# A change to a kernel

A Trainium2 kernel in Tile. Each change is traced through the code before it is run; then its result is given, and at the end why.

## The inputs

From the reference program:

~~~python
D_MODEL = 1024
BATCH = 1
SEQ = 512
DEPTH = 2
CHUNK = 64
QBLOCK = 128
N_A = DEPTH // 2
N_B = DEPTH - N_A
FOX_HEADS = 16
FOX_HEAD_DIM = 64
FOX_WIDTH = FOX_HEADS * FOX_HEAD_DIM
MLA_HEADS = 16
MLA_NOPE = 128
MLA_ROPE = 64
MLA_V = 128
KV_LORA = 256
Q_LORA = 768
ROPE_THETA = 10000.0
D_FF = 2816
CONV_W = 3
EPS = 1e-6
kernel_name = 'hybrid_fox_mla_yoco_convffn'
_drawn_inputs = setup_inputs
def setup_inputs(seed: int = 0) -> dict:
    key = jax.random.key(seed)
    ks = jax.random.split(key, 24)
    f32 = jnp.float32
    res = (2.0 * DEPTH) ** -0.5
    def nrm(k, shape, scale):
        return jax.random.normal(k, shape, f32) * scale
    def gain(k, shape):
        return 1.0 + 0.02 * jax.random.normal(k, shape, f32)
    w_fox_in = jnp.concatenate([
        nrm(ks[2], (N_A, D_MODEL, 3 * FOX_WIDTH), D_MODEL ** -0.5),
        nrm(ks[3], (N_A, D_MODEL, FOX_HEADS), 0.1 * D_MODEL ** -0.5)], axis=-1)
    return {
        'x': jax.random.normal(ks[0], (BATCH, SEQ, D_MODEL), f32),
        'fox_norm': gain(ks[1], (N_A, D_MODEL)),
        'w_fox_in': w_fox_in,
        'b_fox_f': jax.random.uniform(ks[4], (N_A, FOX_HEADS), f32, 1.0, 6.0),
        'w_fox_out': nrm(ks[5], (N_A, FOX_WIDTH, D_MODEL), FOX_WIDTH ** -0.5 * res),
        'kv_in_norm': gain(ks[6], (D_MODEL,)),
        'w_dkv': nrm(ks[7], (D_MODEL, KV_LORA + MLA_ROPE), D_MODEL ** -0.5),
        'kv_norm': gain(ks[8], (KV_LORA,)),
        'w_uk': nrm(ks[9], (KV_LORA, MLA_HEADS * MLA_NOPE), KV_LORA ** -0.5),
        'w_uv': nrm(ks[10], (KV_LORA, MLA_HEADS * MLA_V), KV_LORA ** -0.5),
        'mla_norm': gain(ks[11], (N_B, D_MODEL)),
        'w_dq': nrm(ks[12], (N_B, D_MODEL, Q_LORA), D_MODEL ** -0.5),
        'q_norm': gain(ks[13], (N_B, Q_LORA)),
        'w_uq': nrm(ks[14], (N_B, Q_LORA, MLA_HEADS * (MLA_NOPE + MLA_ROPE)), Q_LORA ** -0.5),
        'w_mla_out': nrm(ks[15], (N_B, MLA_HEADS * MLA_V, D_MODEL), (MLA_HEADS * MLA_V) ** -0.5 * res),
        'ffn_norm': gain(ks[16], (DEPTH, D_MODEL)),
        'w_ffn_in': nrm(ks[17], (DEPTH, D_MODEL, 2 * D_FF), D_MODEL ** -0.5),
        'ffn_conv_w': nrm(ks[18], (DEPTH, CONV_W, 2 * D_FF), CONV_W ** -0.5),
        'ffn_conv_b': nrm(ks[19], (DEPTH, 2 * D_FF), 0.01),
        'w_ffn_out': nrm(ks[20], (DEPTH, D_FF, D_MODEL), D_FF ** -0.5 * res),
        'final_norm': gain(ks[21], (D_MODEL,)),
    }
def setup_inputs(seed=0):
    import zlib
    import numpy as np
    out = dict(_drawn_inputs(seed))
    spreads = {}
    factors = {'fox_norm': 8.0,
     'kv_in_norm': 8.0,
     'kv_norm': 8.0,
     'mla_norm': 8.0,
     'q_norm': 8.0,
     'ffn_norm': 4.981,
     'ffn_conv_b': 8.0,
     'final_norm': 2.744}
    for name, (base, spread) in spreads.items():
        noise = np.random.default_rng([zlib.crc32(name.encode()), seed]).standard_normal(out[name].shape)
        drawn = base * np.exp(spread * noise) if base else spread * noise
        out[name] = __import__('jax').numpy.asarray(drawn.astype(out[name].dtype))
    for name, factor in factors.items():
        out[name] = (out[name] * factor).astype(out[name].dtype)
    return out
~~~

## The kernel

This version passes the check below.

~~~python
from contextlib import ExitStack
import concourse.bass as bass
import concourse.tile as tile
from concourse import mybir
from concourse._compat import with_exitstack
F32 = mybir.dt.float32
F32R = mybir.dt.float32r
AF = mybir.ActivationFunctionType
ALU = mybir.AluOpType
AX = mybir.AxisListType
PSUM = bass.MemoryType.PSUM
DRAM = bass.MemoryType.DRAM
P = 128
S = 512
NT = S // P
D = 1024
KD = D // P
DEPTH = 2
FH, FD = 16, 64
MH, MN, MR, MV = 16, 128, 64, 128
KVL, QL = 256, 768
KQ = QL // P
KL = KVL // P
DFF = 2816
KF = DFF // P
EPS = 1e-6
NEG = -1e38
BIG = 3e38
FSCALE = FD ** -0.5
MSCALE = (MN + MR) ** -0.5
G_FOX, G_FFN, G_KVIN, G_MLA, G_KV, G_Q, G_FIN, G_N = 0, 8, 24, 32, 40, 42, 48, 56
C_ID, C_MF, C_MM, C_COS, C_SIN, C_U, C_N = 0, 128, 640, 1152, 1664, 2176, 2688
R2 = 4
VCH = (0, 384, 768, 1040)
FOX_FILL = {12: (4, (0,) * 4), 13: ((0, 0, 1, 1), (1,) * 4), 14: ((0, 1, 2, 2), (2,) * 4), 15: ((2,), (3,) * 7)}
MLA_FILL = {13: ((), ((0, 6),)), 14: (((0, 6),), ((0, 2), (1, 1))), 15: (((0, 1), (1, 2)), ((1, 5),))}
FIN_POOL = (6, 7)
@with_exitstack
def tile_kernel(ctx, tc, xT_d, gains_d, bf_d, const_d, conv_d, wv_d, wq_d, wk_d, wfo_d,
                wdq_d, wdkv_d, wuqn_d, wuqr_d, wuk_d, wuv_d, wmo_d, wfi_d, wfu_d, out_d):
    nc = tc.nc
    v, a, g, pe = nc.vector, nc.scalar, nc.gpsimd, nc.tensor
    sp = ctx.enter_context(tc.tile_pool(name="sp", bufs=1))
    cp = ctx.enter_context(tc.tile_pool(name="cp", bufs=1))
    wp = ctx.enter_context(tc.tile_pool(name="wp", bufs=2))
    bp = ctx.enter_context(tc.tile_pool(name="bp", bufs=3))
    ps = ctx.enter_context(tc.tile_pool(name="ps", bufs=3, space=PSUM))
    dp = ctx.enter_context(tc.tile_pool(name="dp", bufs=1, space=DRAM))
    cnt = [0]
    def T(pool, shape, dt, tag, bufs=None):
        cnt[0] += 1
        kw = {} if bufs is None else {"bufs": bufs}
        return pool.tile(shape, dt, tag=tag, name=f"{tag}_{cnt[0]}", **kw)
    def acc():
        return T(ps, [P, 512], F32, "acc", 3)
    def att():
        return T(ps, [P, 512], F32, "att", 5)
    def r2():
        return T(cp, [P, 512], F32, "r2", R2)
    def big(k, name):
        return T(bp, [P, 8, 2, S], F32R, "big", 3)[:, :k]
    def f(ap):
        return ap.bitcast(F32)
    def mm3(out, w, x, start, stop):
        (wh, wl), (xh, xl) = w, x
        pe.matmul(out, wh, xh, start=start, stop=False)
        pe.matmul(out, wh, xl, start=False, stop=False)
        pe.matmul(out, wl, xh, start=False, stop=stop)
    def load_w(src, shape, gain=None, eng=None, into=None, pieces=1):
        n = 1
        for s in shape[1:]:
            n *= s
        raw = T(wp, [P, 1024], F32, "raw", 3)[:, :n]
        cuts = [slice(i * n // pieces, (i + 1) * n // pieces) for i in range(pieces)]
        for c in cuts:
            nc.sync.dma_start(raw[:, c], src[:, c])
        if gain is not None:
            k, c = gain
            r3 = raw.rearrange("p (k c) -> p k c", c=n // k)
            g.tensor_tensor(out=r3, in0=r3, in1=c.unsqueeze(2).to_broadcast([P, k, n // k]), op=ALU.mult)
        if into is None:
            into = T(wp, [P, 1024], F32R, "whi", 2), T(wp, [P, 1024], F32R, "wlo", 2)
        hi, lo = (t[:, :n] for t in into)
        for c in cuts:
            a.copy(hi[:, c], raw[:, c])
            (eng or v).tensor_tensor(out=lo[:, c], in0=raw[:, c], in1=f(hi[:, c]), op=ALU.subtract)
        names = " ".join(f"d{i}" for i in range(len(shape) - 1))
        kw = {f"d{i}": shape[i + 1] for i in range(len(shape) - 1)}
        pat = f"p ({names}) -> p {names}"
        return hi.rearrange(pat, **kw), lo.rearrange(pat, **kw)
    gains = sp.tile([P, G_N], F32, name="gains")
    nc.scalar.dma_start(gains, gains_d)
    def gain(base, k):
        return gains[:, base + k:base + k + 1]
    xT = cp.tile([P, KD, S], F32, name="xT")
    idf = cp.tile([P, P], F32, name="idf")
    nc.gpsimd.dma_start(idf, const_d[:, C_ID:C_ID + P])
    small = sp.tile([P, 8], F32, name="small")
    ones, mhalf, warm = small[:, 0:2], small[:, 2:2 + NT], small[:, 6:8]
    v.memset(ones, 1.0)
    ones_r = cp.tile([P, P], F32R, name="ones_r")
    v.memset(f(ones_r), 1.0)
    v.memset(mhalf, -0.5)
    a.activation(warm, ones, AF.Ln)
    class Squares:
        def __init__(self):
            self.sum = None
        def add(self, x_ap, eng, adder=None):
            sq = r2()
            if eng is a:
                a.activation(sq, x_ap, AF.Square)
            else:
                eng.tensor_tensor(out=sq, in0=x_ap, in1=x_ap, op=ALU.mult)
            if self.sum is None:
                self.sum = sq
            else:
                (adder or g).tensor_tensor(out=self.sum, in0=self.sum, in1=sq, op=ALU.add)
    def rstd_of(parts_, n, tiles=range(NT), pt=None):
        pt = att() if pt is None else pt
        m = len(tiles)
        for j, t_ in enumerate(parts_):
            for c, i in enumerate(tiles):
                pe.matmul(pt[:, 2 * c:2 * c + 2], t_[:, i * P:(i + 1) * P], ones, start=(j + c == 0),
                          stop=(j == len(parts_) - 1 and c == m - 1))
        r = T(sp, [P, NT], F32, "rstd", 2)[:, :m]
        v.tensor_scalar(out=r, in0=pt[:, 0:2 * m].rearrange("p (t two) -> p t two", two=2)[:, :, 0],
                        scalar1=1.0 / n, scalar2=EPS, op0=ALU.mult, op1=ALU.add)
        g.tensor_tensor(out=r, in0=r, in1=mhalf[:, :m], op=ALU.pow)
        return r
    def bcast_ps(r, m=NT):
        two = T(sp, [P, 2, NT], F32R, "two", 2)
        rh, rl = two[:, 0, :m], f(two[:, 1, :m])
        v.tensor_copy(rh, r)
        v.tensor_tensor(out=rl, in0=r, in1=f(rh), op=ALU.subtract)
        pt = att()[:, :m * P]
        for j, part in enumerate((f(rh), rl)):
            d = T(cp, [P, 512], F32R, "r2", R2)[:, :m * P]
            for i in range(m):
                v.tensor_scalar(out=d[:, i * P:(i + 1) * P], in0=idf, scalar1=part[:, i:i + 1], scalar2=None, op0=ALU.mult)
            pe.matmul(pt, ones_r, d, start=(j == 0), stop=(j == 1))
        return pt
    def bcast(r, R=None):
        pt = bcast_ps(r)
        if R is None:
            R = T(cp, [P, S], F32, "R", 1)
        a.copy(R, pt)
        return R
    def split_x(dst, k, src, gn):
        if gn is None:
            a.copy(dst[:, k, 0, :], src)
            v.tensor_tensor(out=dst[:, k, 1, :], in0=src, in1=f(dst[:, k, 0, :]), op=ALU.subtract)
        else:
            a.activation(dst[:, k, 0, :], src, AF.Copy, scale=gn)
            v.scalar_tensor_tensor(out=dst[:, k, 1, :], in0=src, scalar=gn, in1=f(dst[:, k, 0, :]),
                                   op0=ALU.mult, op1=ALU.subtract)
    def parts(t, k, sl=slice(None)):
        return t[:, k, 0, sl], t[:, k, 1, sl]
    def attn_scores(p_pool, passes, mask):
        nm = T(p_pool, [P, NT], F32, "nm", 2)
        l = T(p_pool, [P, NT], F32, "l", 2)
        rl = T(p_pool, [P, 16], F32, "rl", 2)[:, :NT]
        es, pts = [], [att() for _ in range(NT)]
        for i, j, first, last, lt, rt in passes():
            pe.matmul(pts[i][:, :(i + 1) * P], lt, rt, start=first, stop=last)
        for i in range(NT):
            n = (i + 1) * P
            e = T(p_pool, [P, n], F32, f"e{i}", 2)
            v.tensor_tensor_reduce(out=e, in0=pts[i][:, :n], in1=mask[:, S - n:], scale=-1.0, scalar=BIG,
                                   op0=ALU.add, op1=ALU.min, accum_out=nm[:, i:i + 1])
            es.append(e)
        def softmax():
            for i in range(NT):
                a.activation(es[i], es[i], AF.Exp, scale=-1.0, bias=nm[:, i:i + 1], accum_out=l[:, i:i + 1])
            v.reciprocal(rl, l)
            for i in range(NT):
                v.tensor_scalar(out=es[i], in0=es[i], scalar1=rl[:, i:i + 1], scalar2=None, op0=ALU.mult)
        return es, softmax
    def by_tile(of, order=None):
        every = [of(i, (i + 1) * P) for i in range(NT)]
        m = len(every[0])
        for js in (order or (range(m),)):
            for i in range(NT):
                for j in js:
                    yield (i, j, j == 0, j == m - 1, *every[i][j])
    def attn_pT(p_pool, es):
        out = []
        for j in range(NT):
            w = S - j * P
            pt = att()
            for i in range(j, NT):
                pe.transpose(out=pt[:, (i - j) * P:(i - j + 1) * P], in_=es[i][:, j * P:(j + 1) * P], identity=idf)
            hi = T(p_pool, [P, w], F32R, f"pth{j}", 1)
            lo = T(p_pool, [P, w], F32R, f"ptl{j}", 1)
            a.copy(hi, pt[:, :w])
            v.tensor_tensor(out=lo, in0=pt[:, :w], in1=f(hi), op=ALU.subtract)
            out.append((hi, lo))
        return out
    def out_tile(pt, loads, nk, src):
        k = 0
        for load, kn in loads:
            wh, wl = load()
            for kk in range(kn):
                mm3(pt, (wh[:, kk, :], wl[:, kk, :]), src(k), k == 0, k == nk - 1)
                k += 1
                yield
    def out_proj(tile_of, gbase):
        xs = big(KD, "xs")
        squares = Squares()
        for d in range(KD):
            pt, steps = tile_of(d)
            for _ in steps:
                pass
            v.tensor_tensor(out=xT[:, d, :], in0=pt, in1=xT[:, d, :], op=ALU.add)
            split_x(xs, d, xT[:, d, :], None if gbase is None else gain(gbase, d))
            squares.add(xT[:, d, :], a if d == KD - 1 else g)
        return xs, squares
    class Rstd:
        def __init__(self, squares):
            self.squares, self.step, self.R, self.todo = squares, 0, None, []
        def after(self, evacuate):
            if self.R is None:
                self.todo.append(evacuate)
                if self.step == 0:
                    self.r = rstd_of([self.squares.sum], D)
                else:
                    self.R = bcast(self.r)
                    for e in self.todo:
                        e(self.R)
                self.step += 1
            else:
                evacuate(self.R)
    def ffn(layer, xs, squares, gbase):
        with tc.tile_pool(name=f"ffn{layer}", bufs=1, reuse_waits="tile") as fp:
            conv = T(fp, [P, 192], F32, "conv", 1)[:, :KF * 8].rearrange("p (j b c) -> p j b c", b=2, c=4)
            nc.gpsimd.dma_start(conv, conv_d[layer])
            act = [big(8, "act0"), big(8, "act1"), T(fp, [P, KF - 16, 2, S], F32R, "act2", 1)]
            rstd = Rstd(squares)
            cs = {}
            def evacuate(j, b, pt, R):
                u = T(fp, [P, S], F32, "u", 3)
                v.tensor_tensor(out=u, in0=pt, in1=R, op=ALU.mult)
                cw = conv[:, j, b, :]
                c = cs[b] = T(fp, [P, S], F32, f"c{b}", 2)
                a.activation(c, u, AF.Identity, scale=cw[:, 2:3], bias=cw[:, 3:4])
                for s in (1, 2):
                    v.scalar_tensor_tensor(out=c[:, s:], in0=u[:, :S - s], scalar=cw[:, 2 - s:3 - s],
                                           in1=c[:, s:], op0=ALU.mult, op1=ALU.add)
                if b == 1:
                    sg = T(fp, [P, S], F32, "sg", 2)
                    a.activation(sg, cs[0], AF.Silu)
                    v.tensor_tensor(out=sg, in0=sg, in1=cs[1], op=ALU.mult)
                    split_x(act[j // 8], j % 8, sg, None)
            for j in range(KF):
                for b in range(2):
                    wh, wl = load_w(wfi_d[layer, j, b], [P, KD, P])
                    pt = acc()
                    for k in range(KD):
                        mm3(pt, (wh[:, k, :], wl[:, k, :]), parts(xs, k), k == 0, k == KD - 1)
                    rstd.after(lambda R, j=j, b=b, pt=pt: evacuate(j, b, pt, R))
            chunks = ((0, 8), (8, 8), (16, 6))
            def load(d, c):
                k0, kn = chunks[c]
                return load_w(wfu_d[layer, d, :, k0 * P:(k0 + kn) * P], [P, kn, P])
            def src(k):
                return parts(act[k // 8], k % 8)
            def tile_of(d):
                pt = acc()
                return pt, out_tile(pt, [(lambda c=c: load(d, c), chunks[c][1]) for c in range(3)], KF, src)
            if layer < DEPTH - 1:
                return out_proj(tile_of, gbase)
            squares = Squares()
            for d in range(KD - 1):
                pt, steps = tile_of(d)
                for _ in steps:
                    pass
                v.tensor_tensor(out=xT[:, d, :], in0=pt, in1=xT[:, d, :], op=ALU.add)
                squares.add(xT[:, d, :], g)
            d, H = KD - 1, S // 2
            pts = [acc()[:, :H] for _ in range(2)]
            tail = r2()
            def half(c, w, h, k0=0, k1=8):
                for kk in range(k0, min(k1, chunks[c][1])):
                    k = chunks[c][0] + kk
                    xh, xl = src(k)
                    sl = slice(h * H, (h + 1) * H)
                    mm3(pts[h], (w[0][:, kk, :], w[1][:, kk, :]), (xh[:, sl], xl[:, sl]), k == 0, k == KF - 1)
            def add(h):
                sl = slice(h * H, (h + 1) * H)
                v.tensor_tensor(out=xT[:, d, sl], in0=pts[h], in1=xT[:, d, sl], op=ALU.add)
                a.activation(tail[:, sl], xT[:, d, sl], AF.Square)
            def factors(h):
                return rstd_of([squares.sum, tail], D, tiles=range(h * NT // 2, (h + 1) * NT // 2))
            def spread(r):
                R = bcast_ps(r, NT // 2)
                Rs = r2()[:, :H]
                a.copy(Rs, R)
                return R, Rs
            def finish(h, R, Rs):
                sl = slice(h * H, (h + 1) * H)
                for i in range(0, KD, 2):
                    o = T(fp, [P, 2, H], F32, "o", 6)
                    for e in range(2):
                        if i + e in FIN_POOL:
                            g.tensor_tensor(out=o[:, e, :], in0=xT[:, i + e, sl], in1=Rs, op=ALU.mult)
                            a.activation(o[:, e, :], o[:, e, :], AF.Copy, scale=gain(G_FIN, i + e))
                        else:
                            v.scalar_tensor_tensor(out=o[:, e, :], in0=xT[:, i + e, sl], scalar=gain(G_FIN, i + e),
                                                   in1=R, op0=ALU.mult, op1=ALU.mult)
                    nc.sync.dma_start(out_d[i:i + 2, :, sl].rearrange("d p t -> p d t"), o)
            w = load(d, 0)
            half(0, w, 0)
            half(0, w, 1)
            ws = [load(d, c) for c in (1, 2)]
            half(1, ws[0], 0)
            half(2, ws[1], 0)
            add(0)
            half(1, ws[0], 1, 0, 4)
            r = factors(0)
            half(1, ws[0], 1, 4, 8)
            half(2, ws[1], 1, 0, 1)
            R = spread(r)
            half(2, ws[1], 1, 1, 6)
            add(1)
            r = factors(1)
            finish(0, *R)
            finish(1, *spread(r))
    with tc.tile_pool(name="fx", bufs=1, reuse_waits="tile") as fp:
        mask = T(fp, [P, S], F32, "mask", 1)
        bfb = T(fp, [P, 64], F32, "bfb", 1)[:, :FH]
        nc.gpsimd.dma_start(bfb, bf_d)
        xraw = big(KD, "xraw")
        V = T(bp, [P, NT, FH, 2 * FD], F32R, "big", 3)
        squares = Squares()
        def load_v(c, kp):
            if c == 2:
                nc.sync.dma_start(xT[:, 2 * kp, :], xT_d[2 * kp])
            w = load_w(wv_d[c][kp], [P, 2, VCH[c + 1] - VCH[c]], pieces=2 if (c, kp) == (2, 0) else 1)
            if c == 2:
                nc.sync.dma_start(xT[:, 2 * kp + 1, :], xT_d[2 * kp + 1])
            return w
        def mm_v(c, kp, w, pts):
            n = VCH[c + 1] - VCH[c]
            for kk in range(2):
                k = 2 * kp + kk
                if c == 2:
                    split_x(xraw, k, xT[:, k, :], gain(G_FOX, k))
                for t in range(NT):
                    xh, xl = parts(xraw, k, slice(t * P, (t + 1) * P))
                    o = pts[t][:, :n]
                    pe.matmul(o, xh, w[0][:, kk, :], start=(k == 0), stop=False)
                    pe.matmul(o, xh, w[1][:, kk, :], start=False, stop=False)
                    pe.matmul(o, xl, w[0][:, kk, :], start=False, stop=(k == KD - 1))
            if c == 2:
                for kk in range(2):
                    squares.add(xT[:, 2 * kp + kk, :], v if kk else a)
        def split_v(c, pts, rs):
            h0, h1 = VCH[c] // FD, min(VCH[c + 1], D) // FD
            for t in range(NT):
                vs = pts[t][:, :(h1 - h0) * FD].rearrange("p (h d) -> p h d", d=FD)
                vh = V[:, t, h0:h1, 0:FD]
                a.activation(vh, vs, AF.Copy, scale=rs[:, t:t + 1])
                v.scalar_tensor_tensor(out=V[:, t, h0:h1, FD:2 * FD], in0=vs, scalar=rs[:, t:t + 1], in1=f(vh),
                                       op0=ALU.mult, op1=ALU.subtract)
        def forget(pts, rs):
            z = T(fp, [P, NT, FH], F32, "z", 1)
            zn = T(fp, [P, NT, FH], F32, "zn", 1)
            for t in range(NT):
                v.scalar_tensor_tensor(out=z[:, t, :], in0=pts[t][:, D - VCH[2]:VCH[3] - VCH[2]],
                                       scalar=rs[:, t:t + 1], in1=bfb, op0=ALU.mult, op1=ALU.add)
            v.tensor_scalar(out=zn, in0=z, scalar1=-1.0, scalar2=None, op0=ALU.mult)
            v.tensor_tensor(out=zn, in0=z, in1=zn, op=ALU.max)
            v.tensor_scalar(out=z, in0=z, scalar1=0.0, scalar2=None, op0=ALU.min)
            a.activation(zn, zn, AF.Exp, scale=-1.0)
            a.activation(zn, zn, AF.Ln, bias=1.0)
            return z, zn
        cum_d = dp.tile([2, FH, 4, S], F32R, name="cum_d")
        def cumulate(z, zn):
            v.tensor_tensor(out=z, in0=z, in1=zn, op=ALU.subtract)
            cps = att()
            for t in range(NT):
                pe.matmul(cps[0:FH, t * P:S], z[:, t, :], U[:, 0:S - t * P], start=(t == 0), stop=(t == NT - 1))
            chi = T(fp, [P, S], F32R, "ptl0", 1)[0:FH]
            clo = T(fp, [P, S], F32R, "m1", 2)[0:FH]
            a.copy(chi, cps[0:FH, :])
            v.tensor_tensor(out=clo, in0=cps[0:FH, :], in1=f(chi), op=ALU.subtract)
            for r, src in ((0, chi), (1, clo)):
                nc.gpsimd.dma_start(cum_d[0, :, r, :], src)
                neg = T(fp, [P, S], F32R, "m2", 2)[0:FH]
                v.tensor_scalar(out=neg, in0=f(src), scalar1=-1.0, scalar2=None, op0=ALU.mult)
                nc.gpsimd.dma_start(cum_d[1, :, 2 + r, :], neg)
        def normalise(ks):
            for k in ks:
                t_ = r2()
                v.tensor_tensor(out=t_, in0=xT[:, k, :], in1=R, op=ALU.mult)
                split_x(xn, k, t_, gain(G_FOX, k))
        steps = [(c, kp) for c in (2, 0, 1) for kp in range(KD // 2)]
        w = load_v(*steps[0])
        U = T(fp, [P, S], F32, "e3", 2)
        nc.gpsimd.dma_start(U, const_d[:, C_U:C_U + S])
        nc.gpsimd.dma_start(mask, const_d[:, C_MF:C_MF + S])
        cst = T(fp, [P, S], F32R, "pth0", 1)[0:FH]
        v.memset(cst.bitcast(F32), 1.0)
        for r in (2, 3):
            nc.gpsimd.dma_start(cum_d[0, :, r, :], cst)
            nc.gpsimd.dma_start(cum_d[1, :, r - 2, :], cst)
        for i, (c, kp) in enumerate(steps):
            if kp == 0:
                pts = [acc() if t < (1 if c == 0 else 2) else att() for t in range(NT)]
            w_next = load_v(*steps[i + 1]) if i + 1 < len(steps) else None
            mm_v(c, kp, w, pts)
            w = w_next
            if (c, kp) == (2, 3):
                pts2 = pts
            elif (c, kp) == (0, 0):
                rs = rstd_of([squares.sum], D, pt=pts2[3][:, 504:512])
                split_v(2, pts2, rs)
            elif (c, kp) == (0, 1):
                zs = forget(pts2, rs)
                R = bcast(rs)
                xn = big(KD, "xn")
            elif (c, kp) == (0, 3):
                split_v(0, pts, rs)
                cumulate(*zs)
            elif c == 1:
                normalise((2 * kp, 2 * kp + 1))
        split_v(1, pts, rs)
        oT = big(KD, "oT")
        qs, ks = {}, {}
        def proj_q(j):
            wh, wl = load_w(wq_d[j], [P, KD, P], eng=g)
            pt = acc()
            for k in range(KD):
                mm3(pt, (wh[:, k, :], wl[:, k, :]), parts(xn, k), k == 0, k == KD - 1)
                if k < KD - 1:
                    yield
            for e in range(2):
                t1 = T(fp, [P, S], F32R, "t1", 4)
                t2 = T(fp, [P, S], F32R, "t2", 4)
                nc.gpsimd.dma_start(t2[64:68], cum_d[0, 2 * j + e])
                src = pt[64 * e:64 * e + 64, :]
                a.activation(t1[0:64], src, AF.Copy, scale=FSCALE)
                v.scalar_tensor_tensor(out=t1[64:128], in0=src, scalar=FSCALE, in1=f(t1[0:64]),
                                       op0=ALU.mult, op1=ALU.subtract)
                a.copy(t2[0:64], f(t1[0:64]))
                qs[2 * j + e] = t1, t2
            yield
        def proj_k(j):
            wh, wl = load_w(wk_d[j], [P, KD, P], eng=g)
            pt = acc()
            for k in range(KD):
                mm3(pt, (wh[:, k, :], wl[:, k, :]), parts(xn, k), k == 0, k == KD - 1)
                if k < KD - 1:
                    yield
            for e in range(2):
                m1 = T(fp, [P, S], F32R, "m1", 2)
                m2 = T(fp, [P, S], F32R, "m2", 2)
                nc.gpsimd.dma_start(m2[64:68], cum_d[1, 2 * j + e])
                src = pt[64 * e:64 * e + 64, :]
                a.copy(m1[0:64], src)
                v.tensor_tensor(out=m2[0:64], in0=src, in1=f(m1[0:64]), op=ALU.subtract)
                a.copy(m1[64:128], f(m1[0:64]))
                ks[2 * j + e] = m1, m2
            yield
        def scores(h):
            (t1, t2), (m1, m2) = qs.pop(h), ks.pop(h)
            def passes(i, n):
                sl = slice(i * P, (i + 1) * P)
                return [(t1[:, sl], m1[:, :n]), (t2[0:68, sl], m2[0:68, :n])]
            es_h, softmax = attn_scores(fp, lambda: by_tile(passes), mask)
            softmax()
            return es_h
        def values(h, pT, op_t):
            e = h % 2
            po = acc()
            for i in range(2):
                for j in range(NT):
                    pe.matmul(po[:, j * P:S], V[:, j, h, :], pT[j][i], start=(i + j == 0), stop=(i == 1 and j == NT - 1))
            tmp = r2()
            a.copy(tmp[0:64], po[64:128, :])
            v.tensor_tensor(out=op_t[64 * e:64 * e + 64, :], in0=po[0:64, :], in1=tmp[0:64], op=ALU.add)
        def wo_tile(d, pt, early):
            def load(c):
                tags = (("m1", 2), ("m2", 2)) if d == 4 else (("t1", 4), ("t2", 4))
                into = [T(fp, [P, S], F32R, t, n) for t, n in tags]
                return load_w(wfo_d[d, :, c * S:(c + 1) * S], [P, KD // 2, P], eng=g, into=into)
            loads = [(lambda c=c: load(c), KD // 2) for c in (0, 1)] if early else [(lambda: load_w(wfo_d[d], [P, KD, P]), KD)]
            return pt, out_tile(pt, loads, KD, lambda k: parts(oT, k))
        def fillers():
            for j in range(1, FH // 2):
                yield from proj_q(j)
                yield from proj_k(j)
        for u in (proj_q(0), proj_k(0)):
            for _ in u:
                pass
        es = {0: scores(0)}
        stream, ahead = fillers(), {}
        def fill(what):
            if isinstance(what, int):
                for _ in range(what):
                    next(stream)
            else:
                for d in what:
                    if d not in ahead:
                        ahead[d] = wo_tile(d, acc() if d < 2 else att(), d >= 2)
                    next(ahead[d][1])
        fill(12)
        for h in range(FH):
            if h + 1 < FH:
                es[h + 1] = scores(h + 1)
            fill(FOX_FILL.get(h, (4, 4))[0])
            pT = attn_pT(fp, es.pop(h))
            fill(FOX_FILL.get(h, (4, 4))[1])
            if h % 2 == 0:
                op_t = r2()
            values(h, pT, op_t)
            if h % 2:
                split_x(oT, h // 2, op_t, None)
        fill((4,) * 7)
        xs, squares = out_proj(lambda d: ahead[d] if d in ahead else wo_tile(d, acc(), False), G_FFN)
    xs, squares = ffn(0, xs, squares, None)
    with tc.tile_pool(name="ml", bufs=1, reuse_waits="tile") as mp:
        cosT = T(mp, [P, S], F32, "cosT", 1)
        sinT = T(mp, [P, S], F32, "sinT", 1)
        nc.gpsimd.dma_start(cosT, const_d[:, C_COS:C_COS + S])
        nc.gpsimd.dma_start(sinT, const_d[:, C_SIN:C_SIN + S])
        qc = T(bp, [P, KQ + KL, S], F32, "big", 3)
        rstd = Rstd(squares)
        def down(w_d, gbase, dst):
            wh, wl = load_w(w_d, [P, KD, P], gain=(KD, gains[:, gbase:gbase + KD]))
            pt = acc()
            for k in range(KD):
                mm3(pt, (wh[:, k, :], wl[:, k, :]), parts(xs, k), k == 0, k == KD - 1)
            rstd.after(lambda R: v.tensor_tensor(out=dst, in0=pt, in1=R, op=ALU.mult))
        def latents(base, nk, Rl, gbase):
            for k in range(nk):
                t_ = r2()
                v.tensor_tensor(out=t_, in0=qc[:, base + k, :], in1=Rl, op=ALU.mult)
                split_x(lat, base + k, t_, gain(gbase, k))
        def swapped(dst, src, sc):
            for i in range(4):
                o, x = slice(32 * i, 32 * i + 32), slice(32 * (i ^ 1), 32 * (i ^ 1) + 32)
                a.activation(dst[o], src[x], AF.Copy, scale=sc)
        def split_ps(dst, pt, sc):
            a.activation(dst[:, 0, :], pt, AF.Copy, scale=sc)
            v.scalar_tensor_tensor(out=dst[:, 1, :], in0=pt, scalar=sc, in1=f(dst[:, 0, :]),
                                   op0=ALU.mult, op1=ALU.subtract)
        rot, tns, kns, Vs = {}, {}, {}, {}
        def mm_lat(w, k0, n):
            pt = acc()
            for k in range(n):
                mm3(pt, (w[0][:, k, :], w[1][:, k, :]), parts(lat, k0 + k), k == 0, k == n - 1)
            return pt
        def mm_rope(j):
            return mm_lat(load_w(wuqr_d[j], [P, KQ, P], eng=g), 0, KQ)
        def turn(pt):
            c, t_ = r2(), r2()
            swapped(t_, pt, MSCALE)
            v.scalar_tensor_tensor(out=c, in0=pt, scalar=MSCALE, in1=cosT, op0=ALU.mult, op1=ALU.mult)
            def end():
                v.tensor_tensor(out=t_, in0=t_, in1=sinT, op=ALU.mult)
                v.tensor_tensor(out=c, in0=c, in1=t_, op=ALU.add)
                return c
            return end
        def split_rot(j, A):
            tr = T(mp, [P, 2, S], F32R, "tr", 1)
            for e in range(2):
                sl, ot = slice(64 * e, 64 * e + 64), slice(64 - 64 * e, 128 - 64 * e)
                a.copy(tr[sl, e, :], A[sl])
                v.tensor_tensor(out=tr[ot, e, :], in0=A[sl], in1=f(tr[sl, e, :]), op=ALU.subtract)
            rot[j] = tr
        def proj_q(h):
            pt = mm_lat(load_w(wuqn_d[h], [P, KQ, P], eng=g), 0, KQ)
            tns[h] = T(mp, [P, 2, S], F32R, "tn", 2)
            split_ps(tns[h], pt, MSCALE)
        def proj_k(h):
            pt = mm_lat(load_w(wuk_d[h], [P, KL, P], eng=g), KQ, KL)
            kns[h] = T(mp, [P, 2, S], F32R, "kn", 2)
            split_ps(kns[h], pt, 1.0)
        def proj_v(j):
            wh, wl = load_w(wuv_d[j], [P, KL, 2 * MV], eng=g)
            Vp = T(mp, [P, NT, 2, 2 * MV], F32R, "Vp", 1)
            for t in range(NT):
                o = acc()[:, :2 * MV]
                for k in range(KL):
                    xh, xl = parts(lat, KQ + k, slice(t * P, (t + 1) * P))
                    pe.matmul(o, xh, wh[:, k, :], start=(k == 0), stop=False)
                    pe.matmul(o, xh, wl[:, k, :], start=False, stop=False)
                    pe.matmul(o, xl, wh[:, k, :], start=False, stop=(k == KL - 1))
                a.copy(Vp[:, t, 0, :], o)
                v.tensor_tensor(out=Vp[:, t, 1, :], in0=o, in1=f(Vp[:, t, 0, :]), op=ALU.subtract)
            Vs[j] = Vp
        def mscores(h):
            tr, tn, kn, e = rot[h // 2], tns.pop(h), kns.pop(h), h % 2
            def passes(i, n):
                sl = slice(i * P, (i + 1) * P)
                return [(tn[:, 0, sl], kn[:, 0, :n]), (tn[:, 0, sl], kn[:, 1, :n]), (tn[:, 1, sl], kn[:, 0, :n]),
                        (tr[:, e, sl], mr[:, 0, :n]), (tr[:, e, sl], mr[:, 1, :n])]
            return attn_scores(mp, lambda: by_tile(passes, (range(3), range(3, 5))), mask)
        def mvalues(h, pT):
            e, Vp = h % 2, Vs[h // 2]
            po = acc()
            for i, c in ((0, 0), (0, 1), (1, 0)):
                for j in range(NT):
                    pe.matmul(po[:, j * P:S], Vp[:, j, c, e * MV:(e + 1) * MV], pT[j][i], start=(i + j + c == 0),
                              stop=(i == 1 and j == NT - 1))
            split_ps(oTs[h // 8][:, h % 8], po, 1.0)
        lat = big(KQ + KL, "lat")
        squares = Squares()
        mr = T(mp, [P, 2, S], F32R, "mr", 1)
        for j in range(KQ):
            down(wdq_d[j], G_MLA, qc[:, j, :])
            if j:
                for i in ((0, 1) if j == 1 else (j,)):
                    squares.add(qc[:, i, :], a, v if j == KQ - 1 else g)
        a.activation(warm, qc[:, KQ - 1, 0:2], AF.Exp, scale=0.0)
        kr = T(mp, [P, 2, S], F32, "kn", 2)
        krt, krs = kr[:, 0, :], kr[:, 1, :]
        down(wdkv_d[KL], G_KVIN, krt)
        r = rstd_of([squares.sum], QL)
        down(wdkv_d[0], G_KVIN, qc[:, KQ, :])
        Rq = bcast(r, T(mp, [P, S], F32, "e3", 2))
        latents(0, KQ - 2, Rq, G_Q)
        swapped(krs, krt, 1.0)
        g.tensor_tensor(out=krt, in0=krt, in1=cosT, op=ALU.mult)
        g.tensor_tensor(out=krs, in0=krs, in1=sinT, op=ALU.mult)
        g.tensor_tensor(out=krt, in0=krt, in1=krs, op=ALU.add)
        down(wdkv_d[1], G_KVIN, qc[:, KQ + 1, :])
        mask = T(cp, [P, S], F32, "R", 1)
        nc.gpsimd.dma_start(mask, const_d[:, C_MM:C_MM + S])
        squares = Squares()
        for k in range(KL):
            squares.add(qc[:, KQ + k, :], a, v)
        latents(KQ - 2, 2, Rq, G_Q + KQ - 2)
        a.copy(mr[:, 0, :], krt)
        g.tensor_tensor(out=mr[:, 1, :], in0=krt, in1=f(mr[:, 0, :]), op=ALU.subtract)
        end = turn(mm_rope(0))
        r = rstd_of([squares.sum], KVL)
        proj_q(0)
        latents(KQ, KL, bcast(r, T(mp, [P, S], F32, "e3", 2)), G_KV)
        split_rot(0, end())
        proj_q(1)
        proj_k(0)
        proj_k(1)
        oTs = [big(8, "oT0"), big(8, "oT1")]
        def mo_tile(d, pt):
            return pt, out_tile(pt, [(lambda c=c: load_w(wmo_d[d, :, c * D:(c + 1) * D], [P, 8, P]), 8) for c in (0, 1)],
                                MH, lambda k: parts(oTs[k // 8], k % 8))
        ahead = {}
        def fill(d, n):
            if d not in ahead:
                ahead[d] = mo_tile(d, acc() if d == 0 else att())
            for _ in range(n):
                next(ahead[d][1])
        es, softmax = {}, {}
        def begin(h):
            es[h], softmax[h] = mscores(h)
        begin(0)
        softmax[0]()
        proj_k(2)
        proj_q(2)
        for h in range(MH):
            more, even = h + 2 < MH, h % 2 == 0
            if even and more:
                end = turn(mm_rope(h // 2 + 1))
            if h + 1 < MH:
                begin(h + 1)
            if not even and more:
                proj_q(h + 2)
            fill_mla = MLA_FILL.get(h, ((), ()))
            for d, n in fill_mla[0]:
                fill(d, n)
            pT = attn_pT(mp, es.pop(h))
            if even:
                proj_v(h // 2)
                if more:
                    split_rot(h // 2 + 1, end())
            if h + 1 < MH:
                softmax[h + 1]()
            if h + 3 < MH:
                proj_k(h + 3)
                if not even:
                    proj_q(h + 3)
            for d, n in fill_mla[1]:
                fill(d, n)
            mvalues(h, pT)
        xs, squares = out_proj(lambda d: ahead[d] if d in ahead else mo_tile(d, acc()), G_FFN + KD)
    ffn(1, xs, squares, None)
def _constants():
    import numpy as np
    c = np.zeros((P, C_N), np.float32)
    i, j = np.arange(P)[:, None], np.arange(P)[None, :]
    c[:, C_ID:C_ID + P] = i == j
    c[:, C_MF + S - P:C_MF + S] = np.where(j <= i, 0.0, NEG)
    c[:, C_MM + S - 64:C_MM + S] = np.where(i < 64, NEG, 0.0)
    pos = np.arange(S, dtype=np.float32)
    inv = (np.float32(10000.0) ** (-np.arange(0, MR, 2, dtype=np.float32) / np.float32(MR))).astype(np.float32)
    ang = (inv[:, None] * pos[None, :]).astype(np.float32)
    cos, sin = np.cos(ang.astype(np.float64)), np.sin(ang.astype(np.float64))
    c[:, C_COS:C_COS + S] = np.concatenate([cos] * 4)
    c[:, C_SIN:C_SIN + S] = np.concatenate([-sin, sin] * 2)
    c[:, C_U:C_U + S] = i <= np.arange(S)[None, :]
    return c
def _layout(a):
    import numpy as np
    a = {k: np.asarray(x) for k, x in a.items()}
    def cols(w, c0, n):
        k = w.shape[0] // P
        return np.ascontiguousarray(w[:, c0:c0 + n].reshape(k, P, n).transpose(1, 0, 2)).reshape(P, k * n)
    def tiles(w, n=P):
        return np.stack([cols(w, c, n) for c in range(0, w.shape[1], n)])
    def vec(x):
        return x.reshape(-1, P).T
    o = {}
    o["xT"] = np.ascontiguousarray(a["x"][0].T).reshape(KD, P, S)
    o["gains"] = np.concatenate([vec(a["fox_norm"][0]), vec(a["ffn_norm"]), vec(a["kv_in_norm"]), vec(a["mla_norm"][0]),
                                 vec(a["kv_norm"]), vec(a["q_norm"][0]), vec(a["final_norm"])], axis=1)
    o["bf"] = np.broadcast_to(a["b_fox_f"], (P, FH))
    o["const"] = _constants()
    cw = np.concatenate([a["ffn_conv_w"], a["ffn_conv_b"][:, None]], axis=1)
    o["conv"] = cw.reshape(DEPTH, 4, 2, KF, P).transpose(0, 4, 3, 2, 1)
    w = a["w_fox_in"][0]
    wv = w[:, 2 * D:]
    for c in range(3):
        n = VCH[c + 1] - VCH[c]
        o[f"wv{c}"] = np.stack([cols(wv[2 * P * k:2 * P * (k + 1)], VCH[c], n) for k in range(KD // 2)])
    o["wq"] = tiles(w[:, :D])
    o["wk"] = tiles(w[:, D:2 * D])
    o["wfo"] = tiles(a["w_fox_out"][0])
    o["wdq"] = tiles(a["w_dq"][0])
    wd = a["w_dkv"]
    o["wdkv"] = tiles(np.concatenate([wd, wd[:, KVL:]], axis=1))
    uq = a["w_uq"][0].reshape(QL, MH, MN + MR)
    o["wuqn"] = tiles(uq[:, :, :MN].reshape(QL, MH * MN))
    o["wuqr"] = tiles(uq[:, :, MN:].reshape(QL, MH * MR))
    o["wuk"] = tiles(a["w_uk"])
    o["wuv"] = tiles(a["w_uv"], 2 * MV)
    o["wmo"] = tiles(a["w_mla_out"][0])
    o["wfi"] = np.stack([np.stack([tiles(x[:, :DFF]), tiles(x[:, DFF:])], axis=1) for x in a["w_ffn_in"]])
    o["wfu"] = np.stack([tiles(x) for x in a["w_ffn_out"]])
    return {k: np.ascontiguousarray(x, dtype=np.float32) for k, x in o.items()}
_ORDER = ["xT", "gains", "bf", "const", "conv", "wv", "wq", "wk", "wfo", "wdq", "wdkv", "wuqn", "wuqr", "wuk", "wuv", "wmo",
          "wfi", "wfu"]
def kernel(**inputs):
    import numpy as np
    import concourse.bacc as bacc
    from concourse.bass_utils import run_bass_kernel_spmd
    arrays = _layout(inputs)
    nc = bacc.Bacc("TRN2", target_bir_lowering=False, num_devices=1)
    aps = {}
    for name, x in arrays.items():
        aps[name] = nc.dram_tensor(f"in_{name}", x.shape, F32, kind="ExternalInput").ap()
    aps["wv"] = [aps[f"wv{c}"] for c in range(3)]
    out = nc.dram_tensor("out_xT", (KD, P, S), F32, kind="ExternalOutput").ap()
    with tile.TileContext(nc) as tc:
        tile_kernel(tc, *[aps[n] for n in _ORDER], out)
    r = run_bass_kernel_spmd(nc, [{f"in_{n}": x for n, x in arrays.items()}], core_ids=[0])
    got = r.results[0]["out_xT"]
    return np.ascontiguousarray(got.reshape(D, S).T)[None]
~~~

## The check

Each version is built for the chip and then run in the instruction-level simulator with its race detector on. The run must end, and the outputs must be finite and agree with the reference within bounds. A version can fail by a data race, a semaphore race, a deadlock, NaN or inf, wrong values, a read of memory that it has not written, or a refusal by the build. The simulator fills memory that was never written with NaN and refuses most reads of bytes that still belong to an earlier tile. Tile gives a tile its slot at its first write; tiles of one tag take their slots in the order in which the code first writes them, while other ready work may be reordered; a deadlock over slots is found when the kernel is built.

## Change 1, to the kernel above

~~~diff
--- before.py
+++ after.py
@@ -98,8 +98,8 @@
     small = sp.tile([P, 8], F32, name="small")
     ones, mhalf, warm = small[:, 0:2], small[:, 2:2 + NT], small[:, 6:8]
     v.memset(ones, 1.0)
-    ones_r = cp.tile([P, P], F32R, name="ones_r")
-    v.memset(f(ones_r), 1.0)
+    onesP = cp.tile([P, P], F32, name="onesP")
+    v.memset(onesP, 1.0)
     v.memset(mhalf, -0.5)
     a.activation(warm, ones, AF.Ln)
     class Squares:
@@ -128,16 +128,10 @@
         g.tensor_tensor(out=r, in0=r, in1=mhalf[:, :m], op=ALU.pow)
         return r
     def bcast_ps(r, m=NT):
-        two = T(sp, [P, 2, NT], F32R, "two", 2)
-        rh, rl = two[:, 0, :m], f(two[:, 1, :m])
-        v.tensor_copy(rh, r)
-        v.tensor_tensor(out=rl, in0=r, in1=f(rh), op=ALU.subtract)
-        pt = att()[:, :m * P]
-        for j, part in enumerate((f(rh), rl)):
-            d = T(cp, [P, 512], F32R, "r2", R2)[:, :m * P]
-            for i in range(m):
-                v.tensor_scalar(out=d[:, i * P:(i + 1) * P], in0=idf, scalar1=part[:, i:i + 1], scalar2=None, op0=ALU.mult)
-            pe.matmul(pt, ones_r, d, start=(j == 0), stop=(j == 1))
+        d, pt = r2()[:, :m * P], att()[:, :m * P]
+        v.tensor_tensor(out=d.rearrange("p (i t) -> p i t", i=m), in0=idf.unsqueeze(1).to_broadcast([P, m, P]),
+                        in1=r.unsqueeze(2).to_broadcast([P, m, P]), op=ALU.mult)
+        pe.matmul(pt, onesP, d, start=True, stop=True)
         return pt
     def bcast(r, R=None):
         pt = bcast_ps(r)
@@ -216,17 +210,18 @@
         return xs, squares
     class Rstd:
         def __init__(self, squares):
-            self.squares, self.step, self.R, self.todo = squares, 0, None, []
+            self.squares, self.steps, self.R, self.todo = squares, 0, None, []
+        def step(self):
+            self.steps += 1
+            if self.steps == KD + 3:
+                self.r = rstd_of([self.squares.sum], D)
+            if self.steps == 2 * KD + 2:
+                self.R = bcast(self.r)
+                for e in self.todo:
+                    e(self.R)
         def after(self, evacuate):
             if self.R is None:
                 self.todo.append(evacuate)
-                if self.step == 0:
-                    self.r = rstd_of([self.squares.sum], D)
-                else:
-                    self.R = bcast(self.r)
-                    for e in self.todo:
-                        e(self.R)
-                self.step += 1
             else:
                 evacuate(self.R)
     def ffn(layer, xs, squares, gbase):
@@ -256,6 +251,7 @@
                     pt = acc()
                     for k in range(KD):
                         mm3(pt, (wh[:, k, :], wl[:, k, :]), parts(xs, k), k == 0, k == KD - 1)
+                        rstd.step()
                     rstd.after(lambda R, j=j, b=b, pt=pt: evacuate(j, b, pt, R))
             chunks = ((0, 8), (8, 8), (16, 6))
             def load(d, c):
@@ -525,11 +521,15 @@
         nc.gpsimd.dma_start(sinT, const_d[:, C_SIN:C_SIN + S])
         qc = T(bp, [P, KQ + KL, S], F32, "big", 3)
         rstd = Rstd(squares)
-        def down(w_d, gbase, dst):
+        def down(w_d, gbase, dst, between=()):
             wh, wl = load_w(w_d, [P, KD, P], gain=(KD, gains[:, gbase:gbase + KD]))
             pt = acc()
+            between = dict(between)
             for k in range(KD):
                 mm3(pt, (wh[:, k, :], wl[:, k, :]), parts(xs, k), k == 0, k == KD - 1)
+                rstd.step()
+                if k in between:
+                    between[k]()
             rstd.after(lambda R: v.tensor_tensor(out=dst, in0=pt, in1=R, op=ALU.mult))
         def latents(base, nk, Rl, gbase):
             for k in range(nk):
@@ -554,8 +554,8 @@
             return mm_lat(load_w(wuqr_d[j], [P, KQ, P], eng=g), 0, KQ)
         def turn(pt):
             c, t_ = r2(), r2()
+            v.scalar_tensor_tensor(out=c, in0=pt, scalar=MSCALE, in1=cosT, op0=ALU.mult, op1=ALU.mult)
             swapped(t_, pt, MSCALE)
-            v.scalar_tensor_tensor(out=c, in0=pt, scalar=MSCALE, in1=cosT, op0=ALU.mult, op1=ALU.mult)
             def end():
                 v.tensor_tensor(out=t_, in0=t_, in1=sinT, op=ALU.mult)
                 v.tensor_tensor(out=c, in0=c, in1=t_, op=ALU.add)
@@ -615,10 +615,14 @@
         a.activation(warm, qc[:, KQ - 1, 0:2], AF.Exp, scale=0.0)
         kr = T(mp, [P, 2, S], F32, "kn", 2)
         krt, krs = kr[:, 0, :], kr[:, 1, :]
-        down(wdkv_d[KL], G_KVIN, krt)
-        r = rstd_of([squares.sum], QL)
-        down(wdkv_d[0], G_KVIN, qc[:, KQ, :])
-        Rq = bcast(r, T(mp, [P, S], F32, "e3", 2))
+        norm = {}
+        def q_sums():
+            norm["q"] = rstd_of([squares.sum], QL)
+        def q_factors():
+            norm["R"] = bcast(norm["q"], T(mp, [P, S], F32, "e3", 2))
+        down(wdkv_d[KL], G_KVIN, krt, {2: q_sums})
+        down(wdkv_d[0], G_KVIN, qc[:, KQ, :], {0: q_factors})
+        Rq = norm["R"]
         latents(0, KQ - 2, Rq, G_Q)
         swapped(krs, krt, 1.0)
         g.tensor_tensor(out=krt, in0=krt, in1=cosT, op=ALU.mult)
@@ -627,14 +631,15 @@
         down(wdkv_d[1], G_KVIN, qc[:, KQ + 1, :])
         mask = T(cp, [P, S], F32, "R", 1)
         nc.gpsimd.dma_start(mask, const_d[:, C_MM:C_MM + S])
-        squares = Squares()
+        kv_sq = []
         for k in range(KL):
-            squares.add(qc[:, KQ + k, :], a, v)
+            kv_sq.append(r2())
+            a.activation(kv_sq[k], qc[:, KQ + k, :], AF.Square)
         latents(KQ - 2, 2, Rq, G_Q + KQ - 2)
         a.copy(mr[:, 0, :], krt)
         g.tensor_tensor(out=mr[:, 1, :], in0=krt, in1=f(mr[:, 0, :]), op=ALU.subtract)
         end = turn(mm_rope(0))
-        r = rstd_of([squares.sum], KVL)
+        r = rstd_of(kv_sq, KVL)
         proj_q(0)
         latents(KQ, KL, bcast(r, T(mp, [P, S], F32, "e3", 2)), G_KV)
         split_rot(0, end())
~~~

### Trace

1. The diff, hunk by hunk.
 - `ones_r` (F32R, [128,128]) becomes `onesP` (F32, same size) in `cp`.
 - `bcast_ps`: the tag `two` in `sp` and the two `r2` halves go; one `r2` tile `d`, one VectorE multiply over two broadcast views, one fp32 matmul into an `att` bank.
 - `Rstd`: a new `step()` counts calls in `steps`; `rstd_of` is emitted at count 11 (`KD + 3`), `bcast` and the queued evacuations at count 18 (`2 * KD + 2`). `after` only queues, or evacuates when `R` exists.
 - `ffn`: `rstd.step()` after each `mm3`.
 - `down`: the same call, plus a `between` dictionary.
 - `turn`: the write of `c` moves before `swapped`.
 - The q norm: `rstd_of` and `bcast` move into callbacks at k=2 and k=0.
 - The kv norm: two `r2` tiles in `kv_sq` are kept and both passed to `rstd_of`, with no add.

2. `onesP` and `bcast_ps`. Is any use of `ones_r` left? Its only reader was the removed `pe.matmul(pt, ones_r, d, ...)`. `onesP` is filled by `v.memset(onesP, 1.0)` before any broadcast. For m=4, `d` is viewed as [128,4,128]; `idf` repeats over i and `r` over t, so column i*128+t of partition p holds idf[p,t]*r[p,i], and the ones matmul leaves r[t,i] in every partition. For m=2, `d` is 256 wide and `r` is [128,2], also consistent. Both matmul operands are fp32 and the output is at most 512 fp32 columns, one bank by the Trainium skill's PSUM page. The two SBUF inputs both start at partition 0. The values hold.

3. `Rstd` in `ffn`, by hand. (j,b)=(0,0): counts 1 to 8, `after` queues pt0. (0,1): counts 9 to 16; at 11, k=2, `rstd_of` reads `squares.sum`, which `out_proj` completed; `after` queues pt1. (1,0): counts 17 to 24; at 18, k=1, `R` is made and pt0 and pt1 are evacuated. Live `acc` tiles are then pt0, pt1, pt2, against 3 buffers, and pt3 is first written after the evacuations are emitted. Does anything in `ffn` use an evacuated result earlier? `cs`, `u` and `act` are touched only inside `evacuate`, and in the order (0,0), (0,1), (1,0). The inserted matmuls write `att` banks, not the open `acc` bank, so the groups keep their bits. Later counts never equal 11 or 18 again. This use closes.

4. `Rstd` in the `ml` block. Here `down(wdq_d[j], G_MLA, qc[:, j, :])` queues a lambda that writes `dst`, a slice of `qc`.
 - j=0: counts 1 to 8, `R` is None, the write of `qc[:, 0, :]` is queued only.
 - j=1: counts 9 to 16; count 11 gives `rstd_of`; count 18 is not reached; `R` is still None and the write of `qc[:, 1, :]` is queued only.
 - Then the unchanged lines run: `if j:` with `for i in ((0, 1) if j == 1 else (j,)): squares.add(qc[:, i, :], a, ...)`.
 What has written `qc[:, 0, :]` and `qc[:, 1, :]` by this point?

5. Every writer of `qc`: only the lambdas `v.tensor_tensor(out=dst, in0=pt, in1=R, op=ALU.mult)` given to `rstd.after`. In the old code the second `after` call built `R` and ran both queued evacuations before returning, so the adds at j=1 found both slices written. Now the two lambdas run at count 18, in j=2 at k=1. The `Square` activations of slices 0 and 1 are traced earlier, when `qc = T(bp, [P, KQ + KL, S], F32, "big", 3)` has no write at all. Dependencies come from the access history in program order, so these reads have no producer; the later lambdas are at best ordered after them. `squares.sum` would be the square of stale or never written bytes, and no schedule can repair it.

6. How does it show? `qc` gets its slot at its first write, which the code places after these reads. The read therefore meets memory without data of this tile: NaN where never written, or bytes of an earlier `big` tile. Whether the builder objects already cannot be told from the printed lines. The access itself is a read before any write. At j=2, by contrast, `after` finds `R` set and writes `qc[:, 2, :]` before its square, so only slices 0 and 1 are hit.

7. The q callbacks. `down(wdkv_d[KL], ..., {2: q_sums})` calls `rstd_of` at k=2, after all squares of the loop are emitted; `q_factors` at k=0 of the next `down` reads `norm["q"]`, set by then. `Rq = norm["R"]` follows that `down`. No name is read unset.

8. The kv norm and `r2`, R2=4. `kv_sq` holds two slots until `rstd_of(kv_sq, KVL)`. The two `latents` temporaries use the other two and are released by their `split_x`; `turn` then needs two for `c` and `t_`. Could this jam? Total live is four, and `rstd_of` needs only PE, an `att` bank and `kv_sq`, none of which waits for `turn`. `proj_q(0)` takes no `r2`, and `bcast` needs one after `kv_sq` is released. No cycle is found. `rstd_of` starts with `j + c == 0` and stops at the last of eight matmuls, so both squares are summed.

9. `turn`: `c` and `t_` are first written in tag order, both from `pt`; VectorE and ScalarE reads of one bank are serialised by Tile. The swap changes no value.

10. Weighing. One certain fault stands: on every schedule, at j=1 of the `wdq` loop, the squares of `qc[:, 0, :]` and `qc[:, 1, :]` are taken before the tile's first write, because the count has reached 16 and the evacuation waits for 18. NaN in the output or a builder objection would be ways for the same fault to show. The forecast is a failure by a read of memory never written or still holding another tile's data.

Verdict before the run: it reads memory that it has not written, or goes out of bounds (chance of passing: 4 in 100).

### Result

The version read memory that it had not written, or went out of bounds.

~~~text
RuntimeError: Attempt to read data for sbuf tensor big_1056_5330 (id: 830) accessed memory that's potentially conflicting with
  - big_671_2839 (line 53, id: 499)
~~~

## Trying a fix

Steps 4 to 6 found this fault: `big_1056_5330` is likely `qc`, read by the j=1 squares while its slot bytes still belong to `big_671_2839`. The repair must take the squares of slices 0 and 1 after count 18, thus at j=2, keeping the later broadcast.

~~~diff
--- before.py
+++ after.py
@@ -610,6 +610,6 @@
         for j in range(KQ):
             down(wdq_d[j], G_MLA, qc[:, j, :])
-            if j:
-                for i in ((0, 1) if j == 1 else (j,)):
+            if j > 1:
+                for i in (range(3) if j == 2 else (j,)):
                     squares.add(qc[:, i, :], a, v if j == KQ - 1 else g)
         a.activation(warm, qc[:, KQ - 1, 0:2], AF.Exp, scale=0.0)
~~~

At j=2 count 18 has run both queued evacuations and `after` has written slice 2, so all three squares follow their producers, and each slice is still added once. Three `r2` squares now come together behind the broadcast's `d`, which fits `R2` = 4. Three `acc` tiles are live at count 18, the full three buffers. The remaining risk is a fault hidden in the later `kv_sq` part. Chance of passing: 90 in 100.

The patched version passed the check.

The pass confirms that squares traced after count 18 find `qc` written, and that no hidden slot jam remained around `kv_sq`; the patched version was not run on a chip. The patch cures the order and keeps the later counts. It gives up tracing the squares of slices 0 and 1 before the third `down` ends. The try's "thus at j=2" is too strict: any point after count 18 and before `q_sums` keeps the reads behind the writes. A callback at k=1 of j=2, through `between`, is one such place, untested.

## Why change 1 failed

The deciding rule is the check's: the simulator refuses most reads of bytes that still belong to an earlier tile, and these squares' reads are among them. In the passing kernel the second `after` built `R` and ran both evacuations at once, before the squares.

A chip would be harmed (not run): the code sums squares of foreign bytes into the q norm, and a dependency recorded on the later write cannot supply that data.

The trace in hindsight. Steps 4 and 5 decided it and hold. The names in the error fit: with `qc` as call 1056 of `T`, counting back through the first `ffn` makes call 671 its `act0`. The error bears out step 6's branch of bytes from an earlier `big` tile; whether the builder objects first is settled too, since the error is a read refused.

Step 8 is false in "`rstd_of` needs only PE, an `att` bank and `kv_sq`": it also takes an `rstd` slot and runs `v.tensor_scalar` and a Pool `pow`. The eight matmuls that free `kv_sq` precede those, so its conclusion stands. The patched version's pass settles its question of a slot jam, since a deadlock over slots is found when the kernel is built. Step 3 is also false in saying that `act` is touched only inside `evacuate`: `src` reads `act` for the `wfu_d` products, but these are traced after every evacuation, so that conclusion stands too.

To carry over. When a change moves a deferred write to a later trigger count, run the count through every loop that uses the helper and check that each read of the deferred destination is traced after the trigger, including reads in lines the change leaves alone.
